# A change to a kernel

A Trainium2 kernel in raw Bass. Each change is traced through the code before it is run; then its result is given, and at the end why.

## The inputs

From the reference program:

~~~python
D_MODEL = 1024
BATCH = 1
SEQ = 512
DEPTH = 1
DEC_BATCH = 8
DEC_SEQ = 1
PAST_LEN = 1024
PAGE_SIZE = 128
MIX_WIDTH = D_MODEL
H_M = 4
MIX_M = MIX_WIDTH // 2
DH_M = MIX_M // H_M
H_A = 4
MIX_A = MIX_WIDTH - MIX_M
DH_A = MIX_A // H_A
H_IDX = 4
D_IDX = 64
TOPK_MAX = 256
N_MEM = 256
H_C = 4
DH_C = D_MODEL // H_C
D_FF = ((8 * D_MODEL // 3 + 127) // 128) * 128
CONV_W = 3
CHUNK = 128
Q_BLOCK = 128
ROPE_THETA = 10000.0
EPS = 1e-6
N_IN = 4 * MIX_M + 2 * H_M + 3 * MIX_A + H_IDX * D_IDX + D_IDX + H_IDX
kernel_name = 'hymba_mlstm_dsa_memxattn_convffn_step'
~~~

The reference program's inputs, by name, type and shape:

~~~text
x_prompt: float32 [1, 512, 1024]
x_sample: float32 [8, 1, 1024]
mem_prompt: float32 [1, 256, 1024]
cache_k: float32 [1, 80, 128, 4, 128]
cache_v: float32 [1, 80, 128, 4, 128]
cache_idx_k: float32 [1, 80, 128, 64]
cache_mem_k: float32 [1, 8, 256, 4, 256]
cache_mem_v: float32 [1, 8, 256, 4, 256]
state_mlstm_c: float32 [1, 8, 4, 128, 128]
state_mlstm_n: float32 [1, 8, 4, 128]
state_mlstm_m: float32 [1, 8, 4]
state_conv: float32 [1, 8, 2, 5632]
page_table: int32 [8, 8]
norm_mix: float32 [1, 1024]
w_in: float32 [1, 1024, 3916]
b_if: float32 [1, 8]
mlstm_norm: float32 [1, 512]
q_norm: float32 [1, 128]
k_norm: float32 [1, 128]
w_out: float32 [1, 1024, 1024]
norm_cross: float32 [1, 1024]
norm_mem: float32 [1, 1024]
w_cq: float32 [1, 1024, 1024]
w_ck: float32 [1, 1024, 1024]
w_cv: float32 [1, 1024, 1024]
w_co: float32 [1, 1024, 1024]
cq_norm: float32 [1, 256]
ck_norm: float32 [1, 256]
norm_ffn: float32 [1, 1024]
w_up: float32 [1, 1024, 5632]
conv_w: float32 [1, 3, 5632]
conv_b: float32 [1, 5632]
w_down: float32 [1, 2816, 1024]
~~~

## The kernel

This version passes the check below. Parts that the changes do not touch are left out, as marked.

~~~python
import numpy as np
from contextlib import ExitStack
import concourse.bass as bass
from concourse import mybir
F32 = mybir.dt.float32
F32R = mybir.dt.float32r
I32 = mybir.dt.int32
U32 = mybir.dt.uint32
ALU = mybir.AluOpType
ACT = mybir.ActivationFunctionType
AX = mybir.AxisListType.X
P = 128
D = 1024
KT = D // P
SEQ = 512
NTT = SEQ // P
B = 8
T = SEQ + B
# ... lines 19 to 25 left out
NFT = DFF // P
# ... lines 27 to 53 left out
def build(nc, A, O, last_stage=99):
    with ExitStack() as ctx:
# ... lines 56 to 69 left out
        ahi = sb("ahi", [P, KT, T], F32R)
        alo = sb("alo", [P, KT, T], F32R)
        ident = sb("ident", [P, P])
# ... lines 73 to 83 left out
        gains = sb("gains", [P, 82])
        cwrows = sb("cwrows", [2 * NFT, 3, P])
        cw = sb("cw", [P, 3, 2 * NFT])
# ... lines 87 to 90 left out
        epsc = sb("epsc", [P, 1])
# ... lines 92 to 95 left out
        G_MIX, G_CROSS, G_MEM, G_FFN, G_CQ, G_ML, G_CB = 0, 8, 16, 24, 32, 34, 38
        R0 = cursor[0]
        def reg(name, shape, at, dt=F32):
            return nc.alloc_sbuf_tensor_at(name, shape, dt, offset=R0 + 4 * at)
# ... lines 100 to 126 left out
        row_ss = tiny[:, 112:117]
        mem_in = reg("mem_in", [P, 2, D], 30048)
        mk_t = reg("mk_t", [P, 2, D], 16576)
        mv_t = reg("mv_t", [P, 2, D], 18656)
        kvT = reg("kvT", [P, 2, NMEM], 23904)
        hmhi = nc.alloc_sbuf_tensor_at("hmhi", [P, KT, NMEM], F32R, offset=ahi_at)
        hmlo = nc.alloc_sbuf_tensor_at("hmlo", [P, KT, NMEM], F32R, offset=ahi_at + 4 * KT * T)
        s_scr = reg("s_scr", [P, 4, 2, B, H], 7400)
        s_sum = reg("s_sum", [P, 4, 2, B], 7656)
        sg = reg("sg", [B * NPG, 2048], 30048)
        ikc = reg("ikc", [D_IDX, B * NPG, 32], 23904)
        x_in = reg("x_in", [P, NTT, D], 4160)
        xs_in = reg("xs_in", [B, D], 8320)
# ... lines 140 to 145 stand in the diff
        m_rot = reg("m_rot", [P, NTT, 3 * P], 8320)
        ms_rot = reg("ms_rot", [B, 3 * P], 9856)
        m_tmp = reg("m_tmp", [P, 2, 5 * D_IDX], 10240)
        iqT = reg("iqT", [P, 3, SEQ], 10880)
        PS = ctx.enter_context(nc.psum_tensor("PS", [P, 8, 512], F32))
        PJ = [PS[:, 0:2, :], PS[:, 2:4, :]]
        TA, TB, XA, XB = (PS[:, b, :] for b in (4, 5, 6, 7))
        consts_in, x_in_s = sem("consts_in"), sem("x_in_s")
        consts_made, vec_ready = sem("consts_made"), sem("vec_ready")
        raw_full = [sem("raw_full0"), sem("raw_full1")]
        hi_full = [sem("hi_full0"), sem("hi_full1")]
        split_full = [sem("split_full0"), sem("split_full1")]
        w_used = [sem("w_used0"), sem("w_used1")]
        out_free = [sem("out_free0"), sem("out_free1")]
        xT_turned, xT_ready, sq_ready, sq_used = sem("xT_turned"), sem("xT_ready"), sem("sq_ready"), sem("sq_used")
        rstd_ready, hs_ready, nhi_ready, nlo_ready = (
            sem("rstd_ready"), sem("hs_ready"), sem("nhi_ready"), sem("nlo_ready"))
        v_step, a_step = sem("v_step"), sem("a_step")
        bank_full = [sem(f"bank{b}_full") for b in range(4)]
        bank_read = [sem(f"bank{b}_read") for b in range(4)]
        BANKS = [TA, TB, XA, XB]
        filled, taken = [0] * 4, [0] * 4
        def pe_bank(pe, b):
            if filled[b]:
                pe.wait_ge(bank_read[b], filled[b])
            filled[b] += 1
            return BANKS[b]
        def rd_bank(eng, b):
            taken[b] += 1
            eng.wait_ge(bank_full[b], taken[b])
            return BANKS[b]
# ... lines 177 to 181 left out
        def S(ins, s=None):
            signal(nc.scalar, ins, a_step if s is None else s)
        def V(ins, s=None):
            signal(nc.vector, ins, v_step if s is None else s)
# ... lines 186 to 198 left out
        def pe_sumsq(pe, stage, k, squares, width):
            pe.wait_ge(sq_ready, KT * stage + k + 1)
# ... lines 201 to 206 left out
        def act_rstd(act, stage, out, width, n):
            act.wait_ge(sq_used, KT * (stage + 1))
            w = width // 2
            for half in range(2):
                S(nc.scalar.activation(out[:, half * w:(half + 1) * w], BANKS[half][:, 0:w], ACT.Ln, bias=epsc[:],
                                       scale=1.0 / n), bank_read[half])
            S(nc.scalar.activation(out[:, 0:width], out[:, 0:width], ACT.Exp, scale=-0.5), rstd_ready)
        def vec_norm(dve, stage, src, r, g0, h, width, lo=None):
            hi, lo = (ahi, alo) if lo is None else lo
            dve.wait_ge(rstd_ready, stage + 1)
            for k in range(KT + 1):
                if k < KT:
                    if KT * stage + k >= 2:
                        dve.wait_ge(nlo_ready, KT * stage + k - 1)
                    nc.vector.scalar_tensor_tensor(h[:, k % 2, 0:width], src[:, k, 0:width], gains[:, g0 + k:g0 + k + 1],
                                                   r[:, 0:width], ALU.mult, ALU.mult).then_inc(hs_ready, 1)
                if k:
                    dve.wait_ge(nhi_ready, KT * stage + k)
                    nc.vector.tensor_tensor(lo[:, k - 1, 0:width], h[:, (k - 1) % 2, 0:width],
                                            hi[:, k - 1, 0:width].bitcast(F32), ALU.subtract).then_inc(nlo_ready, 1)
# ... lines 227 to 250 left out
        def rope(x, t1, t2, out, cos, sin):
# ... lines 252 to 255 left out
            V(nc.vector.tensor_tensor(out[:, :, 0], t1[:, :, 0], t2[:, :, 0], ALU.subtract))
# ... lines 257 to 260 left out
        (misc_tok, gate_abs, gate_ln, iqT_ready, m_rot_ready, iwm_ready, rl_used, rl_ready, sg_full, ikc_full, s_scr_ready,
         s_sum_ready, srow_ready, halves_ready, rows_found, rt_ready, rs_ready, head_sq, head_ss, head_rstd,
         back_ready, sv_stored, stores, pidx_ready) = (sem(x) for x in (
             "misc_tok gate_abs gate_ln iqT_ready m_rot_ready iwm_ready rl_used rl_ready sg_full ikc_full s_scr_ready "
             "s_sum_ready srow_ready halves_ready rows_found rt_ready rs_ready head_sq head_ss head_rstd "
             "back_ready sv_stored stores pidx_ready").split())
        rt_stored = [sem("rt_stored0"), sem("rt_stored1")]
        heads_turned = sem("heads_turned")
        def pe_misc(pe):
# ... lines 270 to 272 left out
            for tt in range(NTT + 1):
                w = P if tt < NTT else B
                bank = pe_bank(pe, tt % 2)
                for f, rows in ((0, P), (1, P), (2, r)):
                    m = nc.tensor.transpose(bank[0:w, f * P:f * P + rows], z_i[0:rows, f, tt * P:tt * P + w],
                                            ident[0:rows, 0:rows])
                m.then_inc(bank_full[tt % 2], 1)
        def pe_idx_back(pe):
            pe.wait_ge(m_rot_ready, NTT + 1)
            for f in range(3):
                bank = pe_bank(pe, f % 2)
                for tt in range(NTT):
                    m = nc.tensor.transpose(bank[:, tt * P:(tt + 1) * P], m_rot[:, tt, f * P:(f + 1) * P], ident[:])
                m.then_inc(bank_full[f % 2], 1)
            bank = pe_bank(pe, 1)
            for h in range(H):
                m = nc.tensor.transpose(bank[0:D_IDX, h * B:(h + 1) * B], ms_rot[:, h * D_IDX:(h + 1) * D_IDX],
                                        ident[0:B, 0:B])
            m.then_inc(bank_full[1], 1)
            pe.wait_ge(iwm_ready, 1)
            m = nc.tensor.matmul(pe_bank(pe, 0)[:, 0:B * H], ones[0:B, :], tiny[0:B, 64:96], start=True, stop=True)
            m.then_inc(bank_full[0], 1)
        def pe_idx_score(pe, qt):
            pe.wait_ge(iqT_ready, 3)
            n = (qt + 1) * P
            for h in range(H):
                r = D_IDX * (h % 2)
                nc.tensor.matmul(pe_bank(pe, h % 2)[:, 0:n], iqT[r:r + D_IDX, h // 2, qt * P:(qt + 1) * P],
                                 iqT[r:r + D_IDX, 2, 0:n], start=True, stop=True).then_inc(bank_full[h % 2], 1)
        def pe_gather(pe, c):
            pe.wait_ge(sg_full, 16 * (c + 1))
            for g in range(4):
                bank = pe_bank(pe, g % 2)
                for r in range(8):
                    m = nc.tensor.transpose(bank[0:D_IDX, r * D_IDX:(r + 1) * D_IDX],
                                            sg[:, (g * 8 + r) * D_IDX:(g * 8 + r + 1) * D_IDX], ident[0:B * NPG, 0:B * NPG])
                m.then_inc(bank_full[g % 2], 1)
# ... lines 310 to 317 left out
            m.then_inc(bank_full[0], 1)
        def pe_sidx(pe):
            pe.wait_ge(s_sum_ready, 1)
            bank = pe_bank(pe, 0)
            for c in range(4):
                m = nc.tensor.transpose(bank[0:2 * B, c * P:(c + 1) * P], s_sum[:, c].rearrange("p g b -> p (g b)"), ident[:])
            m.then_inc(bank_full[0], 1)
            nc.tensor.matmul(pe_bank(pe, 1)[0:2 * B, 0:1], own[:, 0:2, :].rearrange("r h b -> r (h b)"), tiny[0:B, 41:42],
                             start=True, stop=True).then_inc(bank_full[1], 1)
        def pe_turn(pe, name):
# ... lines 328 to 330 left out
            if name[:2] != "mq":
                bank = pe_bank(pe, 0)
                for tt in range(NTT):
                    m = nc.tensor.transpose(bank[:, tt * P:(tt + 1) * P], z[:, tt * P:(tt + 1) * P], ident[:])
                m.then_inc(bank_full[0], 1)
            if name[:2] != "mv":
                i = 0 if name[:2] == "mk" else 1
                nc.tensor.transpose(pe_bank(pe, i)[0:B, 0:P], z[:, SEQ:T], ident[:]).then_inc(bank_full[i], 1)
        def pe_back(pe, g, h):
# ... lines 340 to 342 left out
            for tt in range(NTT):
                m = nc.tensor.transpose(bank[:, tt * P:(tt + 1) * P], rt[:, j % 2, tt, :], ident[:])
            m.then_inc(bank_full[0], 1)
        def pe_back_s(pe, g):
# ... lines 347 to 349 left out
            for h in range(H):
                m = nc.tensor.transpose(bank[:, h * B:(h + 1) * B], src[:, h * DH:(h + 1) * DH], ident[0:B, 0:B])
            m.then_inc(bank_full[1], 1)
        def act_misc(act):
            for tt in range(NTT + 1):
                bank = rd_bank(act, tt % 2)
                dst, w = (m_tok[:, tt, :], P) if tt < NTT else (ms_tok[:], B)
                S(nc.scalar.copy(dst, bank[0:w, 0:N_MISC]), bank_read[tt % 2])
            act.sem_inc(misc_tok, 1)
        def act_gates(act):
            act.wait_ge(gate_abs, 1)
            S(nc.scalar.activation(tiny[:, 0:20], tiny[:, 0:20], ACT.Exp))
            S(nc.scalar.activation(tiny[:, 0:20], tiny[:, 0:20], ACT.Ln, bias=ones[:, 0:1]), gate_ln)
        def act_idx_back(act):
            for f in range(3):
                bank = rd_bank(act, f % 2)
                S(nc.scalar.copy(iqT[:, f, :], bank[:]), bank_read[f % 2])
                act.sem_inc(iqT_ready, 1)
# ... lines 368 to 372 left out
        def act_idx_score(act, qt):
            n = (qt + 1) * P
            for h in range(H):
# ... lines 376 to 380 left out
                act.sem_inc(rl_ready, 1)
        def act_gather(act, c):
            for g in range(4):
# ... lines 384 to 386 left out
                act.sem_inc(ikc_full, 1)
            S(nc.scalar.activation(s_scr[:, c].rearrange("p g b h -> p (g b h)"), rd_bank(act, 0)[:, 0:2 * B * H],
                                   ACT.Relu), bank_read[0])
            act.sem_inc(s_scr_ready, 1)
        def act_sidx(act):
# ... lines 392 to 397 left out
            act.sem_inc(srow_ready, 1)
        def act_rms_small(act, x, n, sem_in, k, sem_out):
            act.wait_ge(sem_in, k)
            S(nc.scalar.activation(x, x, ACT.Ln, bias=epsc[0:x.shape[0]], scale=1.0 / n))
            S(nc.scalar.activation(x, x, ACT.Exp, scale=-0.5), sem_out)
        def act_turn(act, name):
# ... lines 404 to 422 left out
            if g in ("aq", "ak"):
                act.sem_inc(heads_turned, 1)
# ... lines 425 to 430 left out
        def act_back(act, g, h):
# ... lines 432 to 434 left out
            act.sem_inc(back_ready, 1)
# ... lines 436 to 443 left out
        def vec_misc(dve):
# ... lines 445 to 447 left out
            for tt in range(NTT + 1):
                prompt = tt < NTT
                x, rot, w = (m_tok[:, tt], m_rot[:, tt], P) if prompt else (ms_tok[:], ms_rot[:], B)
                tab = rope_i[:, tt] if prompt else rope_is[:]
                cos, sin = (tab[:, a].unsqueeze(1).to_broadcast([w, 5, D_IDX // 2]) for a in range(2))
# ... lines 453 to 455 left out
                if prompt:
                    V(v.tensor_copy(iw_tok[:, tt], x[:, ROT:ROT + H]))
                V(v.tensor_tensor(gt[0:w, tt], x[:, ROT + H:N_MISC], bif[0:w], ALU.add))
# ... lines 459 to 461 left out
            V(v.tensor_tensor(tiny[0:B, 64:96].rearrange("r (b h) -> r b h", b=B), own[:].rearrange("r h b -> r b h"),
                              ms_tok[:, ROT:ROT + H].unsqueeze(1).to_broadcast([B, B, H]), ALU.mult), iwm_ready)
# ... lines 464 to 522 left out
        def pe_sidx_merge(pe):
            pe.wait_ge(halves_ready, 1)
            nc.tensor.matmul(pe_bank(pe, 2)[0:B, 0:2 * TOPK_S], ident[0:2 * B, B:2 * B],
                             svals[:].rearrange("b a k -> b (a k)"), start=True, stop=True).then_inc(bank_full[2], 1)
# ... lines 527 to 661 left out
        def pool_hooks(pool, n):
            c = {2: 0, 8: 1, 10: 2, 12: 3}.get(n)
            if c is not None:
                if c == 0:
                    pool.wait_ge(pidx_ready, 1)
# ... lines 667 to 687 left out
        SEL = [None, (0, 2), (2, 5), (5, 9)]
# ... lines 689 to 697 left out
        def pool_weights(pool, t):
            s = t % 2
            pool.wait_ge(hi_full[s], mem_base(t) + 1)
            nc.gpsimd.tensor_tensor(wlo[:, s], raw[:, s], whi[:, s].bitcast(F32), ALU.subtract).then_inc(split_full[s], 1)
# ... lines 702 to 769 left out
        def pe_att(pe, i):
            if 0 <= i - 1 < N_ATT:
# ... lines 772 to 776 left out
                m.then_inc(bank_full[0], 1)
            if i < N_ATT:
# ... lines 779 to 781 left out
                nc.tensor.matmul(pe_bank(pe, 2 + i % 2)[:, 0:(qt + 1) * P], z_a[:, h, qt * P:(qt + 1) * P],
                                 z_a[:, H + h, 0:(qt + 1) * P], start=True, stop=True).then_inc(bank_full[2 + i % 2], 1)
# ... lines 784 to 792 left out
        def act_att(act, i):
            if 0 <= i - 1 < N_ATT:
# ... lines 795 to 800 left out
                act.sem_inc(p_turned, 1)
# ... lines 802 to 810 left out
        def vec_att(dve, i):
# ... lines 812 to 818 left out
            if i < N_ATT:
# ... lines 820 to 824 left out
                bias = negm[:] if qt == 0 else selb[:, SEL[qt][0]:SEL[qt][1], :].rearrange("p a b -> p (a b)")
# ... lines 826 to 832 left out
        sp = reg("sp_row", [HB, 2 * P + 1], 24544)[:]
        def pe_satt_rows(pe):
# ... lines 835 to 840 left out
            m.then_inc(bank_full[2], 1)
# ... lines 842 to 880 left out
        def vec_satt_k(dve, b):
# ... lines 882 to 885 left out
            dve.sem_inc(k_used, 2)
        def vec_satt_sum(dve, b):
# ... lines 888 to 891 left out
            dve.sem_inc(sx_a, 1)
        def pe_satt_soft(pe):
# ... lines 894 to 898 left out
            nc.tensor.matmul(bank[0:HB, 2 * P:2 * P + 1], own[:].rearrange("r h b -> r (h b)"), tiny[0:B, 40:41],
                             start=False, stop=True).then_inc(bank_full[2], 1)
        def pe_satt_turn(pe):
# ... lines 902 to 905 left out
            nc.tensor.matmul(bank[:, 2 * HB:3 * HB], aw[0:HB, 1, 0:P], ident[0:HB, 0:HB], start=True,
                             stop=True).then_inc(bank_full[3], 1)
# ... lines 908 to 910 left out
        def vec_satt_soft(dve):
# ... lines 912 to 920 left out
            dve.sem_inc(spT_ready, 1)
# ... lines 922 to 937 left out
        def act_satt_v(act):
            act.wait_ge(v_used, B)
            S(nc.scalar.copy(S64[:, 0:HB], BANKS[1][:, 0:HB]), bank_read[1])
            act.sem_inc(satt_act, 1)
# ... lines 942 to 961 left out
        def pe_ml_prep(pe):
# ... lines 963 to 967 left out
            m.then_inc(bank_full[2], 1)
            pe.wait_ge(ab_ready, 1)
            for i in range(2):
# ... lines 971 to 973 left out
                m.then_inc(bank_full[0], 1)
        def act_ml_prep(act):
            for i in range(2):
                S(nc.scalar.copy(rows[:, i], rd_bank(act, 0)[0:H, :]), bank_read[0])
            act.sem_inc(arow_ready, 1)
# ... lines 979 to 987 left out
        def pe_ml_rows(pe, h):
            pe.wait_ge(mrow_ready, 1)
            for i, r in enumerate((2, 1)):
                nc.tensor.matmul(pe_bank(pe, i)[:], rowsel[0:H, h, :], rows[:, r], start=True,
                                 stop=True).then_inc(bank_full[i], 1)
# ... lines 993 to 1001 left out
        def pe_ml_score(pe, h, st):
            n = SEQ - st * P
            nc.tensor.matmul(pe_bank(pe, 2 + st % 2)[:, 0:n], z_m[:, H + h, st * P:(st + 1) * P],
                             z_m[:, h, st * P:SEQ], start=True, stop=True).then_inc(bank_full[2 + st % 2], 1)
# ... lines 1006 to 1015 left out
        def pe_ml(pe, h):
# ... lines 1017 to 1032 left out
            m.then_inc(bank_full[0], 1)
# ... lines 1034 to 1037 left out
            m.then_inc(bank_full[1], 1)
# ... lines 1039 to 1042 left out
            nc.tensor.matmul(pe_bank(pe, 0)[:], ones[:], hsq[:], start=True, stop=True).then_inc(bank_full[0], 1)
        def act_ml_m(act):
            S(nc.scalar.copy(mb[:], rd_bank(act, 0)[:]), bank_read[0])
            act.sem_inc(mb_ready, 1)
        def act_ml_em(act):
            S(nc.scalar.activation(em[:], rd_bank(act, 1)[:], ACT.Exp, scale=-1.0), bank_read[1])
            act.sem_inc(em_ready, 1)
        def act_ml(act, h):
# ... lines 1051 to 1057 left out
            for st in range(NTT):
# ... lines 1059 to 1061 left out
                bias = ab[:, 0, st, h:h + 1]
# ... lines 1063 to 1065 left out
                act.sem_inc(dd_ready, 1)
# ... lines 1067 to 1093 left out
        def vec_ml(dve, h):
# ... lines 1095 to 1097 left out
            for st in range(NTT):
# ... lines 1099 to 1102 left out
                dve.sem_inc(wd_ready, 1)
# ... lines 1104 to 1150 left out
        def pe_mls(pe):
            pe.wait_ge(qm_ready, 1)
            nc.tensor.matmul(pe_bank(pe, 2)[:, 0:4 * HB], ones[0:B, :], qm[:].rearrange("r q h b -> r (q h b)"),
                             start=True, stop=True).then_inc(bank_full[2], 1)
            for b in range(B):
                for i in range(2):
                    nc.tensor.matmul(pe_bank(pe, 2 + i)[:], rowsel[:, b, :], s_tok[:, 1 + i, :], start=True,
                                     stop=True).then_inc(bank_full[2 + i], 1)
# ... lines 1159 to 1163 left out
            nc.tensor.matmul(pe_bank(pe, 0)[:, 0:HB], ones[:], sx[:, 1], start=True, stop=True).then_inc(bank_full[0], 1)
# ... lines 1165 to 1245 left out
        def vec_key_norm(dve):
# ... lines 1247 to 1251 left out
            dve.sem_inc(mk_ready, 1)
# ... lines 1253 to 1285 left out
        def act_mixers(act):
# ... lines 1287 to 1311 left out
            act.sem_inc(mix_stored, 1)
# ... lines 1313 to 1320 left out
        def vec_mixers(dve):
# ... lines 1322 to 1339 left out
            dve.sem_inc(ya_ready, 1)
# ... lines 1341 to 1401 left out
        def sp_stream(sp, stage, start=0):
# ... lines 1403 to 1418 left out
        def pool_split(pool, i):
            for s in range(2):
                pool.wait_ge(hi_full[s], i + (BASE["ck"][s] + 1))
                nc.gpsimd.tensor_tensor(wlo[:, s], raw[:, s], whi[:, s].bitcast(F32), ALU.subtract).then_inc(split_full[s], 1)
        def act_squares(act, stage, f):
            act.wait_ge(out_free[f % 2], BASE["out"][f % 2] + f // 2 + 1)
            act.wait_ge(sq_used, KT * stage + f - 1 if f >= 2 else KT * stage)
            nc.scalar.activation(sq2[:, f % 2], xT[:, f], ACT.Square).then_inc(sq_ready, 1)
# ... lines 1427 to 1436 left out
        def pe_out_tile(pe, i, s):
            pe.wait_ge(split_full[s], BASE["out"][s] + i + 1)
            pe.wait_ge(out_free[s], BASE["out"][s] + i)
            pe_product(s, PJ[s], P, KT, ahi, alo).then_inc(w_used[s], 1)
# ... lines 1441 to 1456 left out
        def act_out_proj(act):
# ... lines 1458 to 1469 left out
            for k in range(KT):
                act.wait_ge(hs_ready, KT + k + 1)
                nc.scalar.copy(ahi[:, k], hs8[:, k]).then_inc(nhi_ready, 1)
# ... lines 1473 to 1487 left out
        def vec_cross_norm(dve):
            v = nc.vector
            dve.wait_ge(rstd_ready, 2)
            for k in range(KT):
                v.scalar_tensor_tensor(hs8[:, k], xT[:, k], gains[:, G_CROSS + k:G_CROSS + k + 1], rstd2[:], ALU.mult,
                                       ALU.mult).then_inc(hs_ready, 1)
            for k in range(KT):
                dve.wait_ge(nhi_ready, KT + k + 1)
                v.tensor_tensor(alo[:, k], hs8[:, k], ahi[:, k].bitcast(F32), ALU.subtract).then_inc(nlo_ready, 1)
        def pe_pair(pe, stage, i, between=None):
            base = BASE[stage]
            for s in range(2):
                pe.wait_ge(split_full[s], i + (base[s] + 1))
                pe.wait_ge(out_free[s], i + base[s])
                pe_product(s, PJ[s], P, KT, ahi, alo).then_inc(w_used[s], 1)
# ... lines 1503 to 1517 left out
        def act_norm(act, stage, src, width, hi):
            for k in range(KT):
                act.wait_ge(sq_used, KT * stage + k - 1 if k >= 2 else KT * stage)
                nc.scalar.activation(sq2[:, k % 2, 0:width], src[:, k, 0:width], ACT.Square).then_inc(sq_ready, 1)
            act_rstd(act, stage, rstd2, width, D)
            for k in range(KT):
                act.wait_ge(hs_ready, KT * stage + k + 1)
                nc.scalar.copy(hi[:, k, 0:width], hs2[:, k % 2, 0:width]).then_inc(nhi_ready, 1)
        def pe_turn_in(pe, k0, k1):
            pe.wait_ge(x_in_s, 16 * (NTT + 1) + 16 * 6)
            if k0 == 0:
# ... lines 1529 to 1531 left out
                m.then_inc(bank_full[2], 1)
            for k in range(k0, k1):
# ... lines 1534 to 1536 left out
                m.then_inc(bank_full[3 - k % 2], 1)
# ... lines 1538 to 1544 left out
        def vec_mem_keys(dve, f0, f1):
            v = nc.vector
            for f in range(f0, f1):
                V(v.tensor_scalar(mkT[:, f], rd_bank(dve, 2 + f % 2)[:, 0:NMEM], gains[:, G_CQ + f % 2:G_CQ + f % 2 + 1], SCALE_C,
                                  ALU.mult, ALU.mult), bank_read[2 + f % 2])
                dve.sem_inc(kn_ready, 1)
        def pe_mem_keys(pe, f0, f1):
            pe.wait_ge(mk_ready, 1)
            for f in range(f0, f1):
# ... lines 1554 to 1556 left out
                m.then_inc(bank_full[2 + f % 2], 1)
# ... lines 1558 to 1639 left out
        def pe_sumsq_prompt(pe, f):
            pe.wait_ge(sq_ready, 2 * KT + f + 1)
# ... lines 1642 to 1667 left out
        def pe_query_first(pe):
# ... lines 1669 to 1671 left out
            for k in range(KT):
                pe.wait_ge(nhi_ready, KT + k + 1)
# ... lines 1674 to 1678 left out
            for k in range(KT):
                pe.wait_ge(nlo_ready, KT + k + 1)
# ... lines 1681 to 1686 left out
        def pe_fused(pe):
# ... lines 1688 to 1693 left out
            for n in range(2, KT):
# ... lines 1695 to 1699 left out
                pe_product(s, PJ[s], P, KT, ahi, alo).then_inc(w_used[s], 1)
# ... lines 1701 to 1725 left out
            pe.wait_ge(nlo_ready, 3 * KT)
# ... lines 1727 to 1734 left out
        def act_query_rstd(act, h):
# ... lines 1736 to 1740 left out
            act.sem_inc(rq_ready, 1)
        def act_cross_exp(act, p):
# ... lines 1743 to 1745 left out
            for i in range(2):
                nc.scalar.activation(px[:, i], XA[:, i * NMEM:(i + 1) * NMEM], ACT.Exp, bias=xpair(1)[:, i:i + 1],
                                     scale=rq[:, q0 + i, h:h + 1], accum_out=xpair(2)[:, i:i + 1]).then_inc(xa_exp, 1)
        def act_cross_scale(act, p):
            act.wait_ge(xa_rec, p + 1)
            for i in range(2):
                nc.scalar.activation(px[:, i], px[:, i], ACT.Identity, scale=xpair(3)[:, i:i + 1]).then_inc(xa_p, 1)
# ... lines 1753 to 1777 left out
        def act_square_prompt(act, f):
            act.wait_ge(out_free[f % 2], BASE["co"][f % 2] + f // 2 + 1)
            act.wait_ge(sq_used, 2 * KT + f - 1 if f >= 2 else 2 * KT)
            nc.scalar.activation(sq2[:, f % 2, 0:SEQ], xT[:, f, 0:SEQ], ACT.Square).then_inc(sq_ready, 1)
        def act_fused(act):
# ... lines 1783 to 1822 left out
            for k in range(KT):
                act.wait_ge(hs_ready, 2 * KT + k + 1)
                nc.scalar.copy(ahi[:, k, 0:SEQ], hs2[:, k % 2, 0:SEQ]).then_inc(nhi_ready, 1)
# ... lines 1826 to 1854 left out
        def vec_sample_rows(dve, i):
# ... lines 1856 to 1860 left out
            dve.sem_inc(ta_read, 1)
        def vec_key_rows(dve, table, n):
            for use in table.get(n, []):
# ... lines 1864 to 1869 left out
                nc.vector.tensor_tensor(k, k, bank.unsqueeze(1).to_broadcast([P, 2, SEQ]), ALU.mult).then_inc(ta_read, 1)
# ... lines 1871 to 1975 left out
        def pool_split_tile(pool, j):
            s = j % 2
            pool.wait_ge(hi_full[s], BASE["co"][s] + j // 2 + 1)
            nc.gpsimd.tensor_tensor(wlo[:, s], raw[:, s], whi[:, s].bitcast(F32), ALU.subtract).then_inc(split_full[s], 1)
        def pool_key(pool, m):
# ... lines 1981 to 1984 left out
            nc.gpsimd.tensor_tensor(k[:], k[:], qb[:, m % 2].unsqueeze(1).to_broadcast([P, 2, D]), ALU.mult).then_inc(kq_ready, 1)
# ... lines 1986 to 2001 left out
        def vec_sample_soft(dve):
            v = nc.vector
            V(v.tensor_copy(xp[:], ta_got(dve, "soft")[0:HB, 0:NMEM]))
            dve.sem_inc(ta_read, 1)
            V(v.tensor_reduce(xc[0:HB, 8:9], xp[:], AX, ALU.max))
            V(v.tensor_scalar(xc[0:HB, 9:10], xc[0:HB, 8:9], -SCALE_C, None, ALU.mult))
            dve.sem_inc(so_dve, 1)
# ... lines 2009 to 2012 left out
            dve.sem_inc(so_dve, 1)
        def vec_sample_turn(dve):
# ... lines 2015 to 2018 left out
            dve.sem_inc(ta_read, 1)
            dve.sem_inc(so_dve, 1)
        def act_sample_soft(act):
            act.wait_ge(so_dve, SO_MAX)
            S(nc.scalar.activation(xp[:], xp[:], ACT.Exp, bias=xc[0:HB, 9:10], scale=SCALE_C, accum_out=xc[0:HB, 10:11]))
            act.sem_inc(so_act, 1)
# ... lines 2025 to 2035 left out
        def act_sample_v(act):
            act.wait_ge(xs_used, B)
            S(nc.scalar.copy(xO[:], TB))
            act.sem_inc(so_act, 1)
        def pe_sample_out(pe):
            pe.wait_ge(so_act, SO_VALUES)
            for c in range(4):
                m = nc.tensor.transpose(XB[:, c * P:(c + 1) * P], xO[:, c * P:(c + 1) * P], ident[:])
            m.then_inc(so_pe, 1)
        def vec_sample_out(dve):
# ... lines 2046 to 2053 left out
            dve.sem_inc(so_dve, 1)
# ... lines 2055 to 2063 left out
        def pe_sample_norm(pe):
            pe.wait_ge(so_act, SO_ROWS)
            for k in range(KT):
                m = nc.tensor.transpose(TA[:, k * B:(k + 1) * B], co_row[:, k * P:(k + 1) * P], ident[0:B, 0:B])
# ... lines 2068 to 2072 left out
        def act_sample_co(act):
# ... lines 2074 to 2077 left out
            act.sem_inc(so_act, 1)
# ... lines 2079 to 2081 left out
            S(a.activation(rstdS[:], TB[:, 0:B], ACT.Ln, bias=epsc[:], scale=1.0 / D))
            a.activation(rstdS[:], rstdS[:], ACT.Exp, scale=-0.5).then_inc(so_act, 1)
            act.wait_ge(so_dve, SO_SCALED)
            a.copy(ahi[:, :, SEQ:T], hS[:]).then_inc(so_act, 1)
        def vec_sample_co(dve):
# ... lines 2087 to 2091 left out
            V(v.tensor_tensor(hS[:], x, rstdS[:].unsqueeze(1).to_broadcast([P, KT, B]), ALU.mult))
            v.tensor_tensor(hS[:], hS[:], gains[:, G_FFN:G_FFN + KT].unsqueeze(2).to_broadcast([P, KT, B]),
                            ALU.mult).then_inc(so_dve, 1)
            dve.wait_ge(so_act, SO_HI)
            v.tensor_tensor(alo[:, :, SEQ:T], hS[:], ahi[:, :, SEQ:T].bitcast(F32), ALU.subtract).then_inc(so_dve, 1)
        def pe_hist(pe):
            pe.wait_ge(hist_in, 16)
            pe.wait_ge(rstd_ready, 3)
            for i in range(2):
                bank = pe_bank(pe, 2 + i)
                for f in range(NFT):
                    m = nc.tensor.transpose(bank[:, f * 2 * B:(f + 1) * 2 * B],
                                            hist_rows[:, (i * NFT + f) * P:(i * NFT + f + 1) * P], ident[0:2 * B, 0:2 * B])
                m.then_inc(bank_full[2 + i], 1)
        def taps(j):
            return cw[:, j].unsqueeze(2).to_broadcast([P, 2 * NFT, B])
        def vec_hist(dve):
# ... lines 2109 to 2115 left out
            V(v.tensor_tensor(hconv[:], hconv[:], gains[:, G_CB:G_CB + 2 * NFT].unsqueeze(2).to_broadcast([P, 2 * NFT, B]),
# ... lines 2117 to 2119 left out
            dve.sem_inc(so_dve, 1)
# ... lines 2121 to 2123 left out
        def act_up(act):
# ... lines 2125 to 2133 left out
            for i in range(NFT):
                r = i % 2
                for s in range(2):
# ... lines 2137 to 2145 left out
                    a.activation(c_bank(s, r)[:], ub[:, s, r, 2:2 + SEQ], ACT.Identity, bias=gains[:, G_CB + f:G_CB + f + 1],
                                 scale=cw[:, 2, f:f + 1]).then_inc(c_made, 1)
# ... lines 2148 to 2157 left out
        def vec_up(dve):
            v = nc.vector
            def conv(i, s):
# ... lines 2161 to 2164 left out
                V(v.scalar_tensor_tensor(c, ub[:, s, r, 1:1 + SEQ], cw[:, 1, f:f + 1], c, ALU.mult, ALU.add))
                V(v.scalar_tensor_tensor(c, ub[:, s, r, 0:SEQ], cw[:, 0, f:f + 1], c, ALU.mult, ALU.add), u_free)
            def low(i):
                dve.wait_ge(hi_made, i + 1)
                v.tensor_tensor(gLo[:, i, 0:SEQ], c_bank(1, i % 2)[:], gHi[:, i, 0:SEQ].bitcast(F32),
                                ALU.subtract).then_inc(g_lo, 1)
            def sample_conv(i0, i1):
# ... lines 2172 to 2176 left out
                dve.sem_inc(so_dve, 1)
            def sample_out(k, i0, i1):
# ... lines 2179 to 2182 left out
                V(v.tensor_tensor(gLo[:, i0:i1, SEQ:T], g, gHi[:, i0:i1, SEQ:T].bitcast(F32), ALU.subtract), gs_lo)
# ... lines 2184 to 2197 left out
        def pe_last(pe):
            for i in range(2 * NFT // 4):
                bank = pe_bank(pe, i % 2)
                for f in range(4):
                    m = nc.tensor.transpose(bank[0:2 + B, f * P:(f + 1) * P], ulast[:, 4 * i + f, :], ident[:])
                m.then_inc(bank_full[i % 2], 1)
# ... lines 2204 to 2240 left out
        def pe_out(pe):
            for o in range(2):
                pe.wait_ge(out_free[o], BASE["down"][o] + KT // 2)
            for k in range(KT):
                bank = pe_bank(pe, k % 2)
                for tt in range(NTT):
                    m = nc.tensor.transpose(bank[:, tt * P:(tt + 1) * P], xT[:, k, tt * P:(tt + 1) * P], ident[:])
                m.then_inc(bank_full[k % 2], 1)
            for i in range(2):
                bank = pe_bank(pe, 2 + i)
                for k in range(4):
                    m = nc.tensor.transpose(bank[0:B, k * P:(k + 1) * P], xT[:, 4 * i + k, SEQ:T], ident[:])
                m.then_inc(bank_full[2 + i], 1)
# ... lines 2254 to 2264 left out
        def vec_out(dve):
            for i in range(2):
                V(nc.vector.tensor_copy(ys_tok[:, i * SEQ:(i + 1) * SEQ], rd_bank(dve, 2 + i)[0:B, :]), bank_read[2 + i])
            dve.sem_inc(so_dve, 1)
# ... lines 2269 to 2328 left out
            pe_out(pe)
        def in_area(k):
            return (PJ[1][:, 0, :], PJ[1][:, 1, :], TB, XA)[k % 4]
        block = ctx.enter_context(nc.Block())
        @block.sync
        def _(sp):
            for t in range(NTT):
                sp.dma_start(x_in[:, t, :], A["x_prompt"][0, t * P:(t + 1) * P, :]).then_inc(x_in_s, 16)
            sp.dma_start(xs_in[:], A["x_sample"][:, 0, :]).then_inc(x_in_s, 16)
            w_in = A["w_in"][0].rearrange("(k p) c -> p k c", p=P)
            for n, (name, col) in enumerate(IN_TILES):
                s, u = uses(n)
# ... lines 2341 to 2346 stand in the diff
                    sp.wait_ge(consts_in, 16 * 20)
                    sp.sem_inc(raw_full[s], 16)
                else:
                    sp.dma_start(raw[:, s], w_in[:, :, col:col + P]).then_inc(raw_full[s], 16)
            sync_tail(sp)
        @block.gpsimd
        def _(pool):
            g = nc.gpsimd
            made = [0]
            def made_by(ins):
                made[0] += 1
                ins.then_inc(consts_made, 1)
                pool.wait_ge(consts_made, made[0])
            for t, v in ((ident, 0.0), (ones, 1.0), (tri, 1.0), (negm, 0.0), (posm, 0.0), (rowsel, 1.0), (own, 1.0),
                         (gt, 0.0), (epsc, EPS)):
                made_by(g.memset(t[:], v))
            made_by(g.affine_select(out=ident[:], in_=ident[:], compare_op=ALU.not_equal, fill=1.0, base=0,
# ... lines 2364 to 2374 left out
            for n in range(N_IN):
# ... lines 2376 to 2378 left out
                g.tensor_tensor(wlo[:, s, :, 0:w], raw[:, s, :, 0:w], whi[:, s, :, 0:w].bitcast(F32),
                                ALU.subtract).then_inc(split_full[s], 1)
# ... lines 2381 to 2383 left out
        def _(act):
            a = nc.scalar
            a.preload_act_table_set("natural_log_exp_and_others")
            for dst, src in (
# ... lines 2388 to 2391 left out
                    (vecs[G_MIX:G_MIX + 8], A["norm_mix"].rearrange("o (a b) -> (o a) b", b=P)),
# ... lines 2393 to 2399 left out
                    (qg[:], A["q_norm"].to_broadcast([P, DH])),
                    (kg[:], A["k_norm"].to_broadcast([P, DH])),
                    (ckg[:], A["ck_norm"].to_broadcast([P, 2 * DH])),
                    (ptw[:], A["page_table"].rearrange("b (g o) -> (b g) o", o=1)),
                    (ptr[:], A["page_table"]),
                    (bif[:], A["b_if"].to_broadcast([P, 2 * H]))):
                act.dma_start(dst, src).then_inc(consts_in, 16)
            def split_hi(n):
                s, u = uses(n)
                w = D_IDX + 3 * H if n == 2 else P
                act.wait_ge(raw_full[s], 16 * (u + 1))
                if u:
                    act.wait_ge(w_used[s], u)
                a.copy(whi[:, s, :, 0:w], raw[:, s, :, 0:w]).then_inc(hi_full[s], 1)
# ... lines 2414 to 2439 stand in the diff
                    act_hooks(act, n, q)
                act.wait_ge(w_used[s], u + 1)
                dst, rows = (z_i[:, n], P) if n < 3 else (z_a[:, n - 3], P) if n < 15 else (z_m[:, n - 15], P)
                if n == 2:
                    dst, rows = z_i[0:D_IDX + 3 * H, 2], D_IDX + 3 * H
                if n + 2 < N_IN:
                    split_hi(n + 2)
                a.copy(dst.rearrange("p (a b) -> p a b", a=2), PJ[s][0:rows, :, 0:HALF]).then_inc(out_free[s], 1)
                act_hooks(act, n, 3)
            act_tail(act)
        @block.vector
        def _(dve):
            v = nc.vector
            dve.wait_ge(x_in_s, 16 * (NTT + 1))
# ... lines 2454 to 2478 stand in the diff
            vec_tail(dve)
        @block.tensor
        def _(pe):
            t = nc.tensor
            pe.wait_ge(consts_made, 15)
            pe.wait_ge(consts_in, 16 * 18)
            t.transpose(pe_bank(pe, 0)[:, 0:82], vecs[:], ident[0:82, 0:82])
            bank = TA
# ... lines 2487 to 2505 stand in the diff
            pe.sem_inc(sq_used, KT)
            for k in range(NTT, KT):
                pe.wait_ge(nlo_ready, k + 1)
                m = pe_product(0, PJ[0], P, KT, ahi, alo, ks=range(k, k + 1))
            m.then_inc(w_used[0], 1)
            for q in range(4):
                pe_hooks(pe, 0, q)
            for n in range(1, N_IN):
                s, u = uses(n)
                m = P if n != 2 else D_IDX + 3 * H
                pe.wait_ge(split_full[s], u + 1)
                if u:
                    pe.wait_ge(out_free[s], u)
                for q in range(4):
                    ins = pe_product(s, PJ[s], m, KT, ahi, alo, ks=range(2 * q, 2 * q + 2))
# ... lines 2521 to 2524 left out
_OUT_SHAPES = [(1, SEQ, D), (B, 1, D), (1, 1, SEQ, H, DH), (1, 1, SEQ, H, DH), (1, 1, SEQ, D_IDX),
# ... lines 2526 to 2545 left out
~~~

## The check

Each version is built for the chip and then run in the instruction-level simulator with its race detector on. The run must end, and the outputs must be finite and agree with the reference within bounds. A version can fail by a data race, a semaphore race, a deadlock, NaN or inf, wrong values, a read of memory that it has not written, or a refusal by the build. The simulator fills memory that was never written with NaN and refuses most reads of bytes that still belong to an earlier tile.

## Change 1, to the kernel above

~~~diff
--- before.py
+++ after.py
@@ -140,6 +140,8 @@
         sq_junk = reg("sq_junk", [P, D], 12416)
         dv_junk = reg("dv_junk", [P, D], 13456)
         xs_n = reg("xs_n", [P, KT, B], 14496)
+        r_diag = reg("r_diag", [P, NTT, P], 14560)
+        r_diag_s = reg("r_diag_s", [B, B], 15072)
         z_i = reg("z_i", [P, 3, T], 4160)
         m_tok = reg("m_tok", [P, NTT, N_MISC], 5720)
         ms_tok = reg("ms_tok", [B, N_MISC], 7048)
@@ -2341,6 +2343,8 @@
                 if u:
                     sp.wait_ge(split_full[s], u)
                 if name == "ikw":
+                    sp.wait_ge(vec_ready, 1)
+                    sp.wait_ge(pidx_ready, 1)
                     w = C_IQ + H * D_IDX
                     sp.dma_start(raw[:, s, :, 0:D_IDX + H], w_in[:, :, w:w + D_IDX + H]).then_inc(consts_in, 16)
                     sp.dma_start(raw[:, s, :, D_IDX + H:D_IDX + 3 * H], w_in[:, :, C_G:C_G + 2 * H]).then_inc(consts_in, 16)
@@ -2414,26 +2418,27 @@
             act.wait_ge(x_in_s, 16 * (NTT + 1))
             for tt in range(2):
                 S(a.activation(sq_junk[:], x_in[:, tt], ACT.Square, accum_out=row_ss[:, tt:tt + 1]))
+            act.wait_ge(sq_ready, KT)
+            act.wait_ge(consts_made, 15)
+            S(a.activation(row_ss[:, 0:NTT], row_ss[:, 0:NTT], ACT.Ln, bias=epsc[:], scale=1.0 / D))
+            S(a.activation(row_ss[:, 0:NTT], row_ss[:, 0:NTT], ACT.Exp, scale=-0.5), rstd_ready)
             S(a.activation(sq_junk[0:B], xs_in[:], ACT.Square, accum_out=row_ss[0:B, NTT:NTT + 1]))
+            S(a.activation(row_ss[0:B, NTT:NTT + 1], row_ss[0:B, NTT:NTT + 1], ACT.Ln, bias=epsc[0:B], scale=1.0 / D))
+            S(a.activation(row_ss[0:B, NTT:NTT + 1], row_ss[0:B, NTT:NTT + 1], ACT.Exp, scale=-0.5), xT_ready)
+            split_hi(0)
             bank = rd_bank(act, 0)
             S(a.copy(gains[:], bank[:, 0:82]), vec_ready)
-            S(a.copy(cw[:], bank[:, 128:260].rearrange("p (j f) -> p j f", j=3)), bank_read[0])
-            S(a.activation(row_ss[0:B, NTT:NTT + 1], row_ss[0:B, NTT:NTT + 1], ACT.Ln, bias=epsc[0:B], scale=1.0 / D))
-            S(a.activation(row_ss[0:B, NTT:NTT + 1], row_ss[0:B, NTT:NTT + 1], ACT.Exp, scale=-0.5))
-            act.wait_ge(sq_ready, KT)
-            S(a.activation(row_ss[:, 0:NTT], row_ss[:, 0:NTT], ACT.Ln, bias=epsc[:], scale=1.0 / D))
-            S(a.activation(row_ss[:, 0:NTT], row_ss[:, 0:NTT], ACT.Exp, scale=-0.5), rstd_ready)
-            for x, r in ((x_in[:, 0], row_ss[:, 0:1]), (x_in[:, 1], row_ss[:, 1:2]), (xs_in[:], row_ss[0:B, NTT:NTT + 1])):
-                S(a.activation(x, x, ACT.Identity, scale=r), xT_ready)
-            split_hi(0)
-            act.wait_ge(hs_ready, 3)
-            S(a.copy(ahi[:, :, SEQ:T], xs_n[:]), xT_ready)
             for k in range(KT):
                 act.wait_ge(xT_turned, k + 1)
                 a.activation(ahi[:, k, 0:SEQ], in_area(k), ACT.Identity, scale=gains[:, G_MIX + k:G_MIX + k + 1]).then_inc(
                     nhi_ready, 1)
+                if k == 2:
+                    act.wait_ge(hs_ready, 3)
+                    S(a.copy(ahi[:, :, SEQ:T], xs_n[:]), xT_ready)
                 if k == 3:
                     split_hi(1)
+                if k == 5:
+                    S(a.copy(cw[:], bank[:, 128:260].rearrange("p (j f) -> p j f", j=3)), bank_read[0])
             for n, (name, _) in enumerate(IN_TILES):
                 s, u = uses(n)
                 for q in range(3):
@@ -2454,25 +2459,32 @@
             for tt in range(2, NTT):
                 V(v.tensor_tensor_reduce(dv_junk[:], x_in[:, tt], x_in[:, tt], 1.0, 0.0, ALU.mult, ALU.add, row_ss[:, tt:tt + 1]))
             dve.sem_inc(sq_ready, KT)
+            dve.wait_ge(consts_made, 15)
+            dve.wait_ge(rstd_ready, 1)
+            for tt in range(NTT - 1):
+                V(v.tensor_scalar(r_diag[:, tt], ident[:], row_ss[:, tt:tt + 1], None, ALU.mult))
+            V(v.tensor_scalar(r_diag[:, NTT - 1], ident[:], row_ss[:, NTT - 1:NTT], None, ALU.mult), hs_ready)
+            dve.wait_ge(xT_ready, 1)
+            V(v.tensor_scalar(r_diag_s[:], ident[0:B, 0:B], row_ss[0:B, NTT:NTT + 1], None, ALU.mult), hs_ready)
             dve.wait_ge(consts_in, 16 * 18)
             ptf = tiny[0:B * NPG, 104:109]
             V(v.tensor_copy(ptf[:, 4:5], ptw[:]))
             for c in range(4):
                 V(v.tensor_scalar(ptf[:, c:c + 1], ptf[:, 4:5], 4.0, float(c), ALU.mult, ALU.add))
             V(v.tensor_copy(pidx[:], ptf[:, 0:4]), pidx_ready)
-            dve.wait_ge(rstd_ready, 1)
-            for tt in range(2, NTT):
-                V(v.tensor_scalar(x_in[:, tt], x_in[:, tt], row_ss[:, tt:tt + 1], None, ALU.mult), hs_ready)
-            dve.wait_ge(vec_ready, 1)
-            V(v.tensor_tensor(xs_n[:], rd_bank(dve, 3)[:, 0:KT * B].rearrange("p (k b) -> p k b", k=KT),
-                              gains[:, G_MIX:G_MIX + KT].unsqueeze(2).to_broadcast([P, KT, B]), ALU.mult), bank_read[3])
-            dve.sem_inc(hs_ready, KT - 2)
-            dve.wait_ge(xT_ready, 4)
-            V(v.tensor_tensor(alo[:, :, SEQ:T], xs_n[:], ahi[:, :, SEQ:T].bitcast(F32), ALU.subtract))
             for k in range(KT):
                 dve.wait_ge(nhi_ready, k + 1)
                 v.scalar_tensor_tensor(alo[:, k, 0:SEQ], in_area(k), gains[:, G_MIX + k:G_MIX + k + 1],
                                        ahi[:, k, 0:SEQ].bitcast(F32), ALU.mult, ALU.subtract).then_inc(nlo_ready, 1)
+                if k == 1:
+                    dve.wait_ge(vec_ready, 1)
+                    V(v.tensor_tensor(xs_n[:], rd_bank(dve, 3)[:, 0:KT * B].rearrange("p (k b) -> p k b", k=KT),
+                                      gains[:, G_MIX:G_MIX + KT].unsqueeze(2).to_broadcast([P, KT, B]), ALU.mult), bank_read[3])
+                    dve.sem_inc(hs_ready, 1)
+                if k == 2:
+                    dve.wait_ge(xT_ready, 2)
+                    V(v.tensor_tensor(alo[:, :, SEQ:T], xs_n[:], ahi[:, :, SEQ:T].bitcast(F32), ALU.subtract), hs_ready)
+            dve.sem_inc(hs_ready, KT - 4)
             for n in range(N_IN):
                 for q in range(4):
                     vec_hooks(dve, n, q)
@@ -2487,19 +2499,23 @@
             for j in range(3):
                 m = t.transpose(bank[:, 128 + j * 44:128 + (j + 1) * 44], cwrows[:, j, :], ident[0:44, 0:44])
             m.then_inc(bank_full[0], 1)
-            pe.wait_ge(xT_ready, 3)
-            bank = pe_bank(pe, 3)
-            for k in range(KT):
-                m = t.transpose(bank[:, k * B:(k + 1) * B], xs_in[:, k * P:(k + 1) * P], ident[0:B, 0:B])
-            m.then_inc(bank_full[3], 1)
-            pe.wait_ge(hs_ready, 2)
+            pe.wait_ge(hs_ready, 1)
             for k in range(KT):
                 if k >= NTT:
                     pe.wait_ge(nlo_ready, k - NTT + 1)
                 for tt in range(NTT):
-                    m = t.transpose(in_area(k)[:, tt * P:(tt + 1) * P], x_in[:, tt, k * P:(k + 1) * P], ident[:])
+                    m = t.matmul(in_area(k)[:, tt * P:(tt + 1) * P], x_in[:, tt, k * P:(k + 1) * P], r_diag[:, tt],
+                                 start=True, stop=True)
                 m.then_inc(xT_turned, 1)
+                if k == 1:
+                    pe.wait_ge(hs_ready, 2)
+                    bank = pe_bank(pe, 3)
+                    for kk in range(KT):
+                        m = t.matmul(bank[:, kk * B:(kk + 1) * B], xs_in[:, kk * P:(kk + 1) * P], r_diag_s[:], start=True,
+                                     stop=True)
+                    m.then_inc(bank_full[3], 1)
                 if k == NTT:
+                    pe.wait_ge(hs_ready, 4)
                     pe.wait_ge(split_full[0], 1)
                 if k >= NTT:
                     pe_product(0, PJ[0], P, KT, ahi, alo, ks=range(k - NTT, k - NTT + 1))
~~~

### Trace

1. The hunks, in diff order.
 - Two new regions: `r_diag` [P, 4, 128] at word 14560, and `r_diag_s` [8, 8] at word 15072.
 - SP gains waits on `vec_ready` and `pidx_ready` before the `ikw` loads, which raise `consts_in`.
 - ACT: the rstd work moves first, the three in-place scalings of `x_in`/`xs_in` disappear, `split_hi(0)` moves before the `gains` copy, and the `xs_n` copy and `cw` copy move into the k loop. `xT_ready` is raised twice instead of four times.
 - DVE: builds `r_diag` and `r_diag_s`, drops its two `x_in` scalings, and moves the `xs_n` and sample `alo` work into the k loop. `hs_ready` is regrouped.
 - PE: transposes become matmuls against the diagonals. The sample ones move behind k == 1, and `hs_ready` 4 is awaited at k == 4.

2. Space. `xs_n` takes 8*8 = 64 words, 14496 to 14560. `r_diag` takes 512 words, to 15072, and `r_diag_s` 8 words, to 15080. `dv_junk` ends at 14480 and `mk_t` begins at 16576. Does a later tile use these words too early? The allocations of `z_a` and `z_m` are left out. Their drains on ACT wait for `w_used[s]` of their own tile. The first `w_used[0]` comes on a PE product issued after every diagonal matmul, and the Trainium skill's TensorE page says matmuls complete in program order. Projection drains therefore cannot overwrite a diagonal in use. Other early occupants are on left-out lines.

3. Who writes the diagonals before PE reads them? DVE waits `consts_made` 15, which covers `ident`, then `rstd_ready` 1. ACT raises that after Exp over `row_ss[:, 0:4]`. Columns 0 and 1 come from ACT squares issued through `S`. Columns 2 and 3 come from DVE, closed by `sq_ready` KT, which ACT awaits. ACT also waits `consts_made` 15, covering `epsc`. The four `V` writes follow, and the last raises `hs_ready` to 1. PE waits for 1. Column 4 gets its square, Ln and Exp on ACT, then `xT_ready` = 1, which DVE awaits before `r_diag_s`. While DVE reads columns 0 to 3, ACT writes only column 4. `ptf` is columns 104 to 108, disjoint from 112 to 116.

4. The body of `signal` is left out. Its use everywhere, for instance `V(..., bank_read[3])` followed by `dve.sem_inc`, treats the helper as completing the instruction. The new uses have the same form as the removed `V(..., hs_ready)` and `S(..., xT_ready)`. One new pattern is a `V` on `hs_ready` after a bare `sem_inc`.

5. Is the matmul the right arithmetic? The stationary operand `x_in[:, tt, k*P:(k+1)*P]` is [128 tokens, 128 features], and the moving one is diag(r) over tokens. The TensorE page gives `lhsT.T @ rhs`, so the output is [features, tokens] = x transposed, each token column scaled by r. That equals scaling and then transposing. For samples, [8,128] transposed times [8,8] gives [128,8]. All four operands are F32 in SBUF and outputs go to PSUM in 512-byte column pieces. Inputs are finite, so the off-diagonal zeros add nothing.

6. Does `start=True` on several pieces of one bank harm an accumulation? The PSUM page says `first_mm` clears bits of the whole bank, not data. Pieces in one area never accumulate. The running accumulation is in `PJ[0]`, banks 0 and 1. `in_area` is banks 2, 3, 5, 6 and the sample bank is 7. No bank is shared with that open group.

7. Areas by trips. At k = 0 to 3 the areas are fresh. ACT waits `xT_turned` k+1, writes `ahi` and raises `nhi_ready`; DVE then reads the same bank, after ACT. At k = 4 PE waits `nlo_ready` 1, so area 0 is read out by both engines. At k = 7 it waits 4. ACT reading `cw` from bank 4 at k == 5 meets no PE writer: `pe_bank(pe, 0)` was filled once, and a second fill waits `bank_read[0]` 1, raised by that copy. The variable `bank` on ACT still names bank 4.

8. Is there a cycle? PE issues k = 0 and 1, then awaits `hs_ready` 2, which depends only on the sample rstd and DVE. It fills bank 7. DVE after k == 1 has `vec_ready`, reads bank 7 and raises `hs_ready` to 3. ACT after k == 2 awaits 3, copies `xs_n` to `ahi[:, :, SEQ:T]`, and raises `xT_ready` to 2. DVE after k == 2 awaits 2, writes sample `alo`, and raises `hs_ready` to 4. PE at k == 4 awaits 4, then `split_full[0]` 1. Only `nlo_ready` 1 was needed before that. PE had already issued k = 2 and 3, so ACT and DVE had their inputs. No cycle appears.

9. Counts. `hs_ready`: 1+1+1+1+4 = 8 = KT, which later waits such as `KT + k + 1` expect. Each intermediate value comes from DVE in order. `xT_ready` ends at 2, formerly 4. The other printed waits on it are only 1 and 2; any on left-out lines cannot be judged. `sq_ready` stays at 8 and `rstd_ready` at 1.

10. Gains reads. DVE at k == 0 reads `gains` without its former earlier `vec_ready` wait. Is that exposed? It waits `nhi_ready` 1, raised by an ACT instruction issued after the completed `gains` copy. The order holds. The `xs_n` product keeps its own `vec_ready` wait.

11. Earlier `split_hi(0)` lets Pool raise `split_full[0]` to 1 early, so SP could start `ikw` while PE or DVE still waits on `consts_in` 16*18. The two extra increments could then meet a wait meant for constants. `vec_ready` 1 follows PE's wait, because ACT needs bank 4 filled. `pidx_ready` 1 follows DVE's. Both printed waits are passed before SP adds to the count. Neither signal needs tile 2, so SP does not block itself; later loads are only delayed.

12. Removed in-place writes: does anything expect scaled `x_in`? The printed consumers are PE's matmuls. The later `pe_turn_in` waits `x_in_s` 16*5 + 96, a fresh load. The sample `ahi` and `alo` are complete before the first product through `hs_ready` 4.

13. Forecast. The riskiest new access is PE's read of `r_diag` and of the sample columns of `ahi`/`alo`, closed by `hs_ready` 1, 2 and 4. The early `ikw` load, which might race on `consts_in`, is closed by the two SP waits. What remains is unseen use of `xT_ready` or of words 14560 to 15080. A pass is expected.

Verdict before the run: it passes the check (chance of passing: 84 in 100).

### Result

The version passed the check.

## Why change 1 passed

A near version failed with a semaphore race:

~~~text
SemaphoreRace: SP (I-219) increments semaphore 100:consts_in from 288 to 304 and is not ordered after PE (I-5527)'s wait for it >= 288, which can be met by Activation (I-850) (incremented it to 16), Activation (I-851) (incremented it to 32), Activation (I-852) (incremented it to 48), Activation (I-853) (incremented it to 64), Activation (I-854) (incremented it to 80), Activation (I-855) (incremented it to 96), Activation (I-856) (incremented it to 112), Activation (I-857) (incremented it to 128), Activation (I-858) (incremented it to 144), Activation (I-859) (incremented it to 160), Activation (I-860) (incremented it to 176), Activation (I-861) (incremented it to 192), Activation (I-862) (in [cut]
~~~

From that version to this one:

~~~diff
--- before.py
+++ after.py
@@ -2344,4 +2344,6 @@
                     sp.wait_ge(split_full[s], u)
                 if name == "ikw":
+                    sp.wait_ge(vec_ready, 1)
+                    sp.wait_ge(pidx_ready, 1)
                     w = C_IQ + H * D_IDX
                     sp.dma_start(raw[:, s, :, 0:D_IDX + H], w_in[:, :, w:w + D_IDX + H]).then_inc(consts_in, 16)
@@ -2465,4 +2467,10 @@
             dve.wait_ge(xT_ready, 1)
             V(v.tensor_scalar(r_diag_s[:], ident[0:B, 0:B], row_ss[0:B, NTT:NTT + 1], None, ALU.mult), hs_ready)
+            dve.wait_ge(consts_in, 16 * 18)
+            ptf = tiny[0:B * NPG, 104:109]
+            V(v.tensor_copy(ptf[:, 4:5], ptw[:]))
+            for c in range(4):
+                V(v.tensor_scalar(ptf[:, c:c + 1], ptf[:, 4:5], 4.0, float(c), ALU.mult, ALU.add))
+            V(v.tensor_copy(pidx[:], ptf[:, 0:4]), pidx_ready)
             for k in range(KT):
                 dve.wait_ge(nhi_ready, k + 1)
@@ -2477,11 +2485,5 @@
                     dve.wait_ge(xT_ready, 2)
                     V(v.tensor_tensor(alo[:, :, SEQ:T], xs_n[:], ahi[:, :, SEQ:T].bitcast(F32), ALU.subtract), hs_ready)
-                    dve.sem_inc(hs_ready, KT - 4)
-            dve.wait_ge(consts_in, 16 * 18)
-            ptf = tiny[0:B * NPG, 104:109]
-            V(v.tensor_copy(ptf[:, 4:5], ptw[:]))
-            for c in range(4):
-                V(v.tensor_scalar(ptf[:, c:c + 1], ptf[:, 4:5], 4.0, float(c), ALU.mult, ALU.add))
-            V(v.tensor_copy(pidx[:], ptf[:, 0:4]), pidx_ready)
+            dve.sem_inc(hs_ready, KT - 4)
             for n in range(N_IN):
                 for q in range(4):
~~~

The risky point is `consts_in`, which counts both ACT's constant loads and SP's two `ikw` loads. The change puts `split_hi(0)` ahead of the `gains` copy. Pool can then raise `split_full[0]` before PE passes `pe.wait_ge(consts_in, 16 * 18)`, and `split_full[0]` was SP's only gate on this slot.

The near version lacked the two SP waits. Its message says so directly: SP raises `consts_in` from 288 to 304, unordered after PE's wait for 288.

In this version `sp.wait_ge(vec_ready, 1)` closes that. ACT raises `vec_ready` after `rd_bank(act, 0)`, and PE fills that bank only after its constants wait. In the old kernel the same order came from `split_hi(0)` standing after the `gains` copy.

`sp.wait_ge(pidx_ready, 1)` orders SP after DVE's own wait for 288, which the message does not name. In the near version that block stood after DVE's k loop. Here it stands before it, so SP's new wait does not depend on that loop.

The race is an increment that goes past a waited value and is ordered neither after that wait nor after the increments that the wait counted. It names PE's wait only. In the old kernel no printed line orders SP's loads after DVE's wait, and that kernel passed, so no run shows that the `pidx_ready` wait was needed. The diagonal matmuls hold by the code: the four `r_diag` writes precede `hs_ready` 1, and `r_diag_s` precedes 2. The skill's `lhsT.T @ rhs` makes them scaled transposes.

On a chip. No chip run of this version is shown, and a pass in the simulator leaves that open.

The trace in hindsight. The forecast was right. Step 11 decided it: it predicted the early `ikw` load racing on `consts_in` and named both SP waits with the wait each one puts SP after. The near run confirms the PE half; the DVE half has no run of its own. One clause of step 5 is false: the sample outputs are pieces of 8 F32 columns, 32 bytes, and only the prompt pieces are 512 bytes. Nothing rests on it, since both kinds stay inside one bank. The recounts agree: 16*18 = 288, `hs_ready` 1+1+1+1+4 = 8, `r_diag` ends at 15072 and `r_diag_s` at 15080. Step 4 rested on the left-out body of `signal`, and steps 2 and 9 left open unseen users of the words and of `xT_ready`. The pass settles these for the simulator only.

To carry over. When a change starts a stage earlier, look for a semaphore shared by two load streams, and check that the later stream's increments are still ordered, for every engine's wait on the earlier total, after that wait or after the increments that it counted.
